# A change to a kernel

A Trainium2 kernel in raw Bass. Each change is traced through the code before it is run; then its result is given, and at the end why.

## The inputs

From the reference program:

~~~python
D_MODEL = 1024
BATCH = 1
SEQ = 1024
DEPTH = 1
GLA_HEADS = 4
GLA_V = D_MODEL // 2
GLA_DV = GLA_V // GLA_HEADS
GLA_DK = GLA_DV // 2
GLA_QK = GLA_HEADS * GLA_DK
GLA_GATE_RANK = 16
GLA_GATE_NORMALIZER = 16.0
HGRN_HEADS = 4
HGRN_V = D_MODEL - GLA_V
HGRN_DV = HGRN_V // HGRN_HEADS
HGRN_DK = 128
HGRN_K = HGRN_HEADS * HGRN_DK
MIX_WIDTH = GLA_V + HGRN_V
CHUNK = 64
D_FF = 4 * D_MODEL
N_MOD = 6
EPS = 1e-6
IN_SPLITS = (GLA_QK, GLA_QK, GLA_V, GLA_GATE_RANK, GLA_V,
             HGRN_K, HGRN_K, HGRN_V, HGRN_V)
IN_WIDTH = sum(IN_SPLITS)
IN_OFFSETS = [int(o) for o in np.cumsum(IN_SPLITS)[:-1]]
kernel_name = "hymba_style_gla_hgrn2_adaln_layer"
_drawn_inputs = setup_inputs
def setup_inputs(seed: int = 0) -> dict:
    key = jax.random.key(seed)
    ks = jax.random.split(key, 14)
    nrm = jax.random.normal
    f32 = jnp.float32
    return {
        "x": nrm(ks[0], (BATCH, SEQ, D_MODEL), f32),
        "c": nrm(ks[1], (BATCH, D_MODEL), f32),
        "w_ada": nrm(ks[2], (DEPTH, D_MODEL, N_MOD * D_MODEL), f32) * (D_MODEL ** -0.5),
        "b_ada": nrm(ks[3], (DEPTH, N_MOD * D_MODEL), f32) * 0.02,
        "w_in": nrm(ks[4], (DEPTH, D_MODEL, IN_WIDTH), f32) * (D_MODEL ** -0.5),
        "gla_gate_w2": nrm(ks[5], (DEPTH, GLA_GATE_RANK, GLA_QK), f32) * (GLA_GATE_RANK ** -0.5),
        "gla_gate_b2": nrm(ks[6], (DEPTH, GLA_QK), f32) * 0.02,
        "gla_norm_g": 1.0 + 0.02 * nrm(ks[7], (DEPTH, GLA_DV), f32),
        "hgrn_lb_logits": nrm(ks[8], (DEPTH + 1, HGRN_K), f32) * 0.1,
        "hgrn_norm_g": 1.0 + 0.02 * nrm(ks[9], (DEPTH, HGRN_DV), f32),
        "w_out": nrm(ks[10], (DEPTH, MIX_WIDTH, D_MODEL), f32) * (MIX_WIDTH ** -0.5),
        "w_mlp1": nrm(ks[11], (DEPTH, D_MODEL, D_FF), f32) * (D_MODEL ** -0.5),
        "w_mlp2": nrm(ks[12], (DEPTH, D_FF, D_MODEL), f32) * (D_FF ** -0.5),
        "final_norm_g": 1.0 + 0.02 * nrm(ks[13], (D_MODEL,), f32),
    }
def setup_inputs(seed=0):
    import zlib
    import numpy as np
    out = dict(_drawn_inputs(seed))
    spreads = {}
    factors = {'gla_gate_b2': 8.0,
     'gla_norm_g': 8.0,
     'hgrn_lb_logits': 8.0,
     'hgrn_norm_g': 8.0,
     'final_norm_g': 2.838}
    for name, (base, spread) in spreads.items():
        noise = np.random.default_rng([zlib.crc32(name.encode()), seed]).standard_normal(out[name].shape)
        drawn = base * np.exp(spread * noise) if base else spread * noise
        out[name] = __import__('jax').numpy.asarray(drawn.astype(out[name].dtype))
    for name, factor in factors.items():
        out[name] = (out[name] * factor).astype(out[name].dtype)
    return out
~~~

## The kernel

This version passes the check below. Parts that the changes do not touch are left out, as marked.

~~~python
from contextlib import ExitStack
import concourse.bass as bass
from concourse import mybir
F32 = mybir.dt.float32
F32R = mybir.dt.float32r
U8 = mybir.dt.uint8
U32 = mybir.dt.uint32
ACT = mybir.ActivationFunctionType
ALU = mybir.AluOpType
P = 128
D = 1024
T = 1024
KT = D // P
HALF = T // 2
CH = 64
NC = T // CH
TT = T // P
DFF = 4 * D
EPS = 1e-6
# ... lines 20 to 25 left out
KH = KT // 2
P1, P2, P3, P4, P5, P6, P7 = range(7)
# ... lines 28 to 31 left out
RING = 7
NORM_BANK = (0, 2, 1, 3) * 4
PLAIN = 16
PER_GROUP = 14
UP_GROUPS = DFF // 512
MLP_GROUPS = 2 * UP_GROUPS
LAST = MLP_GROUPS - 1
PRODUCTS = PLAIN + PER_GROUP * (MLP_GROUPS - 1)
# ... lines 40 to 47 left out
def number_of(g, prod, x):
    return PLAIN + PER_GROUP * (g - 1) + 2 * order_of(g).index(prod) + x
def plain_of(prod):
    half, r = divmod(prod - 7, 4)
    return half, r // 2, r % 2
def low_by_vector(n):
    g, prod, _ = product_at(n)
    return 1 <= g < UP_GROUPS and prod in (P5, P7, P6, P3)
LOW_NUMBER = [sum(low_by_vector(m) == low_by_vector(n) for m in range(n + 1)) for n in range(PRODUCTS)]
DOWN = number_of(UP_GROUPS, P1, 0)
BORDER = (DOWN - 1, DOWN, DOWN + 1)
def first_loaded(n):
    g, prod, x = product_at(n)
    return [(prod, None)] if g == UP_GROUPS - 1 and x == 1 else []
def first_high_at(n):
    parts = {DOWN - 8: (P1,), DOWN - 2: (P5,), DOWN - 1: (P2,), DOWN: (P7,), DOWN + 1: (P6,), DOWN + 2: (P3, P4)}.get(n, ())
    return [(i, part) for i in parts for part in range(2)] + (first_loaded(n - 3) if n > 3 else [])
def first_low_at(n):
    parts = {DOWN - 7: (P1,), DOWN - 2: (P5,), DOWN - 1: (P2,), DOWN + 1: (P7,), DOWN + 2: (P6,),
             DOWN + 3: (P3, P4)}.get(n, ())
    return [(i, part) for i in parts for part in range(2)] + (first_loaded(n - 4) if n > 4 else [])
FIRST_HIGH = [what for n in range(PRODUCTS) for what in first_high_at(n)]
FIRST_LOW = [what for n in range(PRODUCTS) for what in first_low_at(n)]
def sum_number(g, kind, x):
    if g == LAST:
        at = {"S3": 2 * x, "S2": 2 * x + 1, "S1": 4 + x, "S4": 6 + x}[kind]
    else:
        at = {"S1": x, "S3": 2 + 2 * x, "S2": 3 + 2 * x, "S4": 6 + x}[kind]
    return 8 * (g - 1) + at + 1
def operand_number(fill, prod):
    return (P5, P7, P6, P4).index(prod) + 1 if fill == 0 else 4 + 7 * (fill - 1) + MID_ORDER.index(prod) + 1
# ... lines 79 to 84 stand in the diff
    if own == "P":
        s[0] += [("z", 0, 0, 2), ("z", 0, 1, 3)]
    if prev == "P":
        s[0] += [("v", 1, 0, 0), ("k", 0, 0, 1)]
        s[1] += [("up", q, 0, q) for q in range(4)]
        s[2] += [("sc", 0, 0, 0), ("sc", 1, 0, 1), ("v", 1, 1, 2), ("k", 0, 1, 3)]
        s[3] += [("o", 0, 0, 2), ("o", 1, 0, 3), ("sc", 0, 1, 0), ("sc", 1, 1, 1)]
        s[4] += [("up", 4, 1, 0), ("up", 5, 1, 1), ("ss", 0, 0, 2), ("ss", 1, 0, 3)]
# ... lines 93 to 133 left out
def update_chunks(prev, q):
    per = 2 if prev == "P" else 4
    first = 2 * per * (q // 2) + q % 2
# ... lines 137 to 145 left out
ADA_SLOT = [(0, 1, 2, 3, 4, 5, 7, 8)[n % 8] if n < 16 else n % 6 if n < 32 else (2, 3, 6)[(n - 32) % 3] for n in range(48)]
def hybrid_layer(nc, x, c, w_ada, b_ada, w_in, gate_w2, gate_b2, gla_g, lb_logits, hgrn_g, w_out, w1, w2,
                 final_g, out):
    steps = {name: attention_steps(*kinds) for name, kinds in GROUPS.items()}
    with ExitStack() as ctx:
        sem = lambda name: ctx.enter_context(nc.semaphore(name))
        bank = lambda name: ctx.enter_context(nc.psum_tensor(name, [P, HALF], F32))
        def at(name, kb, shape, dt=F32):
            return nc.alloc_sbuf_tensor_at(name, shape, dt, offset=int((17 + kb) * 1024))
        xT = at("xT", 0, [P, KT, T])
# ... lines 156 to 172 left out
        acc = [at(f"acc{q}", 188.5 + 2 * q, [P, HALF]) for q in range(4)]
        x_again = [at(f"x_again{i}", 196.5 + 2 * i, [P, HALF]) for i in range(2)]
        squares_end = at("squares_end", 64, [P, 4, HALF])
        out_stage = at("out_stage", 96, [P, TT, D])
# ... lines 177 to 201 left out
        gain = at("gain", 196.5, [P, D])
        fin = at("fin", 200.5, [P, TT, 4])
# ... lines 204 to 210 left out
        ident = at("ident", 203, [P, P])
# ... lines 212 to 214 left out
        mod = at("mod", 206, [P, 48])
# ... lines 216 to 223 left out
        UB = [bank(f"unit_bank{i}") for i in range(4)]
        SB = [bank(f"small_bank{i}") for i in range(4)]
        rows_loaded, gain_loaded = sem("rows_loaded"), sem("gain_loaded")
# ... lines 227 to 231 left out
        squared, rms, diag_ready = sem("squared"), sem("rms"), sem("diag_ready")
        squares2, sum2, rms_ready = sem("squares2"), sem("sum2"), sem("rms_ready")
        ada_added, ada_sum = sem("ada_added"), sem("ada_sum")
        scaled_x, normalised, modulated = sem("scaled_x"), sem("normalised"), sem("modulated")
# ... lines 236 to 240 left out
        filled = {k: sem(f"{k}_filled") for k in ("rows", "x", "stat", "ada", "z", "v", "k", "sc", "up", "o", "ss", "y")}
        read = {"rows": sem("cols_ready"), "x": sem("xT_ready"), "stat": sem("stat_ln"), "ada": sem("mod_ready"),
# ... lines 243 to 262 left out
        bank_read = {i: sem(f"bank_read{i}") for i in op_place}
# ... lines 264 to 266 left out
        acc_added = sem("acc_added")
        y_sum = sem("y_sum")
        stored = sem("stored")
        def tok(t, half):
            return t[:, half * HALF:(half + 1) * HALF]
        def row(t, k):
            return t[:, k] if isinstance(k, int) else t[:, bass.ds(k, 1)].rearrange("p a b -> p (a b)")
        def col(t, j):
            return t[:, j:j + 1] if isinstance(j, int) else t[:, bass.ds(j, 1)]
# ... lines 276 to 285 left out
        def tile_of(g, x, mi):
            return 4 * (g % 2) + 2 * x + mi
        def place_of(g, x):
            return (g // 2 if g < UP_GROUPS else BLOCK_ORDER[(g - UP_GROUPS) // 2]), 2 * (g % 2) + x
        MB = [[UB[2], UB[1], UB[0], UB[3]], [SB[0], SB[3], SB[1], SB[2]]]
        OB = (UB[2], UB[0], UB[3], UB[1])
        def mlp_bank(x, prod):
            if prod >= 7:
                half, mi, _ = plain_of(prod)
                return MB[x][PLAIN_BANK[mi, half]][:, :]
            return MB[x][BANK[prod]][:, :]
        def nth(g, x, prod=None):
            return 2 * (g - (prod in (P1, P5, P7))) + x + 1
# ... lines 299 to 306 left out
        def h_place(half, k):
            return (((P1, P2), (P6, P3))[half][k // KH], k % KH)
        def groups(e, group):
            group("P0", 0, None)
            group("P1", 1, None)
            group("H0", 2, 0)
            with e.Fori(1, 4) as h:
# ... lines 314 to 320 stand in the diff
        def split_source(n):
            g, prod, x = product_at(n)
            if prod >= 7:
                return quarter[x][(prod - 7) % 4][:, :, :]
            i = {P1: 0, P2: 1, P4: 3, P6: 0}.get(prod)
            return (wr_full[n % RING] if i is None else quarter[x][i])[:, :, :]
        def wait_ada(e, n):
# ... lines 328 to 331 left out
        def _(sp):
            def load_x(t):
                sp.dma_start(x_stage[t][:, :], x[0, t * P:(t + 1) * P, :]).then_inc(x_loaded[t], 16)
            def load_unit(u, slot, w, r, q):
                if not isinstance(u, int) or u >= 2:
                    sp.wait_ge(wlo_ready, u - 1)
                src = w[0, bass.ds(r, D), bass.ds(q, P)].rearrange("(k p) m -> p k m", p=P)
                sp.dma_start(raw[slot][:, :, :], src).then_inc(raw_loaded[slot], 16)
            def load_ada(n):
# ... lines 341 to 344 left out
                if n == 34:
                    sp.wait_ge(filled["z"], 4)
                g, k, h = ada_piece(n)
                if g == 0:
                    src = w_ada[0, k * P:(k + 1) * P, 0:2 * D].rearrange("p (a n) -> p a n", a=2)
                    sp.dma_start(ada_slots[slot][:, :].rearrange("p (a n) -> p a n", a=2),
                                 src[:, :, h * (D // 2):(h + 1) * (D // 2)]).then_inc(ada_loaded[slot], 16)
# ... lines 352 to 389 left out
            def load_quarter(g, pr, i):
# ... lines 391 to 402 left out
                mi, kh = divmod(i, 2)
# ... lines 404 to 434 left out
            for v in range(4, OUT_HALVES):
                load_out(v)
                if v == 11:
                    sp.wait_ge(unit_read[0], U_MLP)
                    sp.dma_start(x_dram[:, :, 0:HALF], xT[:, :, 0:HALF]).then_inc(x_spilled, 16)
            sp.wait_ge(unit_read[1], U_MLP)
            sp.dma_start(x_dram[:, :, HALF:T], xT[:, :, HALF:T]).then_inc(x_spilled, 16)
            for g in range(MLP_GROUPS):
                up, swap = g < UP_GROUPS - 1, g >= UP_GROUPS - 1 and g % 2 == 1 and g < LAST
                more = g < LAST
                if g == LAST - 1:
                    sp.wait_ge(x_added, 2 * KT)
                    sp.dma_start(gain[:, :], final_g.rearrange("(a n) -> a n", a=1).broadcast_to([P, D])
                                 ).then_inc(gain_loaded, 16)
# ... lines 449 to 475 left out
                if swap:
                    load_operand(g, P6)
                if g == 0:
                    for pr in range(2):
                        store_hidden(g, pr, P2)
# ... lines 481 to 485 left out
                if up:
                    for pr in range(2):
                        for i in (P5, P6, P7):
# ... lines 489 to 491 left out
                if up:
                    for pr in range(2):
                        for i in (P2, P4) if g else (P4,):
                            store_hidden(g, pr, i)
                if swap:
                    load_operand(g, P4)
                if UP_GROUPS + 1 <= g < UP_GROUPS + 5:
# ... lines 499 to 508 stand in the diff
        @block.gpsimd
        def _(pool):
            def low(u, slot):
                pool.wait_ge(whi_ready, u + 1)
                pool.tensor_tensor(w_lo[slot][:, :, :], raw[slot][:, :, :], w_hi[slot][:, :, :].bitcast(F32),
                                   ALU.subtract).then_inc(wlo_ready, 1)
            pool.memset(ones[:, :], 1.0).then_inc(consts, 1)
            pool.memset(ident[:, :], 0.0).then_inc(consts, 1)
# ... lines 517 to 519 left out
            pool.affine_select(out=ident[:, :], in_=ident[:, :], compare_op=ALU.not_equal, fill=1.0, base=0,
# ... lines 521 to 527 left out
            pool.memset(eps, EPS).then_inc(consts, 1)
            pool.memset(one, 1.0).then_inc(consts, 1)
            def low_tiles(n, full, hi, lo, half, tiles):
# ... lines 531 to 552 left out
            def hidden_sums(n):
# ... lines 554 to 563 left out
                if g < UP_GROUPS and (prod == P4 or prod >= 7 and plain_of(prod) == (1, 1, 1)):
                    pool.wait_ge(hid_ready[P2], nth(g, x))
                    pool.wait_ge(hid_ready[P6], nth(g, x))
                    if g:
                        pool.wait_ge(staged[P4], 32 * g)
                    pool.tensor_tensor(hid[x][P4][:, :], hid[x][P2][:, :], hid[x][P6][:, :], ALU.subtract
                                       ).then_inc(hid_ready[P4], 1)
            for v in range(OUT_HALVES - 1):
# ... lines 572 to 576 left out
                pool.tensor_tensor(tok(t1, v // KT), tok(t1, v // KT), squares[:, v % 4, :], ALU.add).then_inc(sum2, 1)
# ... lines 578 to 585 left out
        def _(act):
# ... lines 587 to 607 left out
            def modulate(dst, k, half, shift, scale):
                act.activation(tok(dst[:, k], half), tok(dst[:, k], half), ACT.Identity, bias=col(mod, shift + k),
                               scale=col(mod, scale + k)).then_inc(modulated, 1)
            def square_x(t):
# ... lines 612 to 614 left out
                act.activation(flat(squares[:, 2 * (t % 2):2 * (t % 2) + 2, :]), x_stage[t][:, :], ACT.Square,
                               accum_out=x_stat[:, t:t + 1]).then_inc(squared, 1)
# ... lines 617 to 876 left out
            def first_group(n):
                g, prod, x = product_at(n)
                half, mi, kh = plain_of(prod)
# ... lines 880 to 884 left out
                act.activation(hid[x][kind][:, :], mlp_bank(x, prod), ACT.Relu).then_inc(bank_read[freed], 1)
                act.wait_ge(bank_read[freed], nth(0, x))
                act.activation(hid[x][kind][:, :], hid[x][kind][:, :], ACT.Square
                               ).then_inc(b12_ready if kind == "B12" else hid_ready[kind], 1)
            def up_product(n):
                g, prod, x = product_at(n)
                h = hid[x]
                if prod == P1:
                    act.wait_ge(prod_done, n + 1)
                    if g > 1:
                        act.wait_ge(bank_read[P6], nth(g - 1, x))
                    else:
                        act.wait_ge(filled["stat"], 2)
                    act.activation(p1_sb[x][:, :], mlp_bank(x, P1), ACT.Copy).then_inc(bank_read[P1], 1)
                if prod == P2:
                    act.wait_ge(prod_done, n + 1)
                    act.wait_ge(staged[P1], 32 * g)
                    act.wait_ge(hid_ready[P5], nth(g - 1, x))
                    act.activation(h[P1][:, :], mlp_bank(x, P2), ACT.Relu).then_inc(bank_read[P2], 1)
                    act.wait_ge(bank_read[P2], nth(g, x))
                    act.activation(h[P1][:, :], h[P1][:, :], ACT.Square).then_inc(hid_ready[P1], 1)
            def hidden_of(n):
                g, prod, x = product_at(n)
                h = hid[x]
                if prod == P6:
                    act.wait_ge(bank_read[P6], nth(g, x))
                    relu_squared(h[P3][:, :], h[P3][:, :], hid_ready[P3])
                if prod == P3:
                    act.wait_ge(bank_read[P3], nth(g, x))
                    relu_squared(h["B12"][:, :], h["B12"][:, :], b12_ready)
                if prod == P4:
                    act.wait_ge(bank_read[P4], nth(g, x))
                    relu_squared(h[P2][:, :], h[P2][:, :], hid_ready[P2])
            def first_operands(n):
# ... lines 919 to 931 left out
                if n == 18:
                    act.wait_ge(t_full, 4)
                    act.wait_ge(op_ready, operand_number(0, P6))
                    high_operand(P4)
            def first_down(n):
                for i, part in first_high_at(n):
                    high_first(i, part)
# ... lines 939 to 941 left out
            for n in range(PRODUCTS):
                g, prod, x = product_at(n)
                if 0 < g < UP_GROUPS:
                    up_product(n)
                if n + RING < PRODUCTS and n not in BORDER:
                    high_weights(n + RING)
                if g == 0:
                    for done in {6: (1, 3), 7: (5, 7), 9: (9,), 11: (11,), 13: (13,), 15: (15,)}.get(n, ()):
                        first_group(done)
                if 0 < g < UP_GROUPS:
                    hidden_of(n)
                first_operands(n)
                first_down(n)
                if n == BORDER[-1]:
                    for later in BORDER:
                        high_weights(later + RING)
                if n >= 5 and fills_after(n - 5):
# ... lines 959 to 976 stand in the diff
                return pe.matmul(out_ap, left, right, start=start, stop=stop)
            def half_unit(u, j, half, hi, lo, ready=None, tiles=range(KT)):
                dst = UB[(2 * j + half) % 4]
                if tiles[0] == 0:
                    if not isinstance(u, int) or u >= 2:
                        pe.wait_ge(unit_read[half], u - 1)
                    pe.wait_ge(wlo_ready, u + 1)
                for k in tiles:
# ... lines 985 to 987 left out
                    ah, al = tok(hi[:, k], half), tok(lo[:, k], half)
                    product(dst[:, :], wh, ah, k == 0, False)
                    product(dst[:, :], wh, al, False, False)
                    mm = product(dst[:, :], wl, ah, False, k == KT - 1)
                if tiles[-1] == KT - 1:
                    mm.then_inc(unit_filled[half], 1)
            def split_ready(use):
                def ready(k, half):
                    if use == 0:
                        pe.wait_ge(lo_dve, 8 * (k // 4) + 4 * half + k % 4 + 1)
                    elif k % 2:
# ... lines 999 to 1002 left out
            def turn(src, b):
                for i, tile in enumerate(src):
                    mm = pe.transpose(SB[b][:, i * P:(i + 1) * P], tile, ident[:, :])
                return mm
            def ada(g, q, b):
                pe.wait_ge(ada_added, 8 * (q // 2 + 1) if g == 0 else 16 * (g + 1))
                turn([ada_acc[:, (4 * q + j) * P:(4 * q + j + 1) * P] for j in range(4)], b).then_inc(filled["ada"], 1)
            def step(prev, p, gi, u0):
# ... lines 1011 to 1013 left out
                if kind == "z":
                    pe.wait_ge(unit_read[half], 1)
                    mm = product(SB[b][:, :], w2s[:, gi * P:(gi + 1) * P], tok(glr, half))
                elif kind == "v":
# ... lines 1018 to 1021 left out
                    mm = turn([vT[which][:, t * P:(t + 1) * P] for t in range(4 * half, 4 * half + 4)], b)
                elif kind == "k":
                    pe.wait_ge(k_end_ready, gi)
                    mm = turn([k_end[:, t * P:(t + 1) * P] for t in range(4 * half, 4 * half + 4)], b)
                else:
                    at_n = split_number(prev, which, half)
                    if at_n is None:
                        pe.wait_ge(o_squared, before("o", gi) + n + 1)
                        mm = product(SB[b][:, :], ones[:, :], stat[:, which, :])
                    else:
                        pe.wait_ge(sq_lo_ready, before("split", gi) + at_n + 1)
                        product(SB[b][:, :], ones_r[:, :], sq_hi[:, which, :], True, False)
                        mm = product(SB[b][:, :], ones_r[:, :], sq_lo[:, which, :], False, True)
                mm.then_inc(filled[kind], 1)
            def rows_of(prev, which):
                return slice(CH * which, CH * which + CH) if prev == "P" else slice(0, P)
            def scores(prev, pieces, gi):
                pe.wait_ge(k_rel_ready, gi)
                pe.wait_ge(q_rel_ready, gi)
                for i in range(4):
                    for _, which, half, b, _ in pieces:
                        mine = rows_of(prev, which)
                        t = slice((4 * half + i) * P, (4 * half + i + 1) * P)
                        mm = product(SB[b][:, i * P:(i + 1) * P], k_rel[mine, t], q_rel[mine, t])
                        if i == 3:
                            mm.then_inc(filled["sc"], 1)
            def updates(prev, pieces, gi):
                width = 2 if prev == "P" else 1
                for _, _, half, _, _ in pieces:
                    pe.wait_ge(read["k"], before("k", gi) + half + 1)
                    pe.wait_ge(read["v"], before("v", gi) + (half + 1 if prev == "P" else 0))
                chunks = [update_chunks(prev, which) for _, which, _, _, _ in pieces]
                for place in range(len(chunks[0])):
                    for mine, (_, which, half, b, _) in zip(chunks, pieces):
                        if place < len(mine):
                            n = mine[place]
                            r = slice(CH * (n % 2), CH * (n % 2) + CH)
                            dst = SB[b][:, place * P * width:(place + 1) * P * width]
                            mm = product(dst, k_nat[r, (n // 2) % 4, :], v_nat[r, 0:width, n // 2, :])
                            if place == len(mine) - 1:
                                mm.then_inc(filled["up"], 1)
            def outputs(prev, pieces, gi):
# ... lines 1064 to 1073 left out
                for c in range(8):
                    for _, which, half, b, _ in pieces:
                        n = 8 * half + c
                        mine = rows_of(prev, which)
                        mm = pe.matmul(SB[b][:, c * CH:(c + 1) * CH], state[mine, n, :], q_cum[mine, n * CH:(n + 1) * CH],
# ... lines 1079 to 1097 left out
            for n in range(2 * TT):
# ... lines 1099 to 1107 left out
                for i in range(4):
                    mm = product(UB[NORM_BANK[n]][:, i * P:(i + 1) * P],
# ... lines 1110 to 1158 left out
            def out_unit(v):
                half, m = divmod(v, KT)
                dst = OB[v % 4][:, :]
# ... lines 1162 to 1167 left out
                for k in range(KT):
# ... lines 1169 to 1174 left out
                    mm = product(dst, wl, ah, False, k == KT - 1)
                mm.then_inc(unit_filled[half], 1)
            for v in range(OUT_HALVES):
                out_unit(v)
                if v == KT:
                    pe.wait_ge(read["o"], before("o", 7))
                    pe.wait_ge(read["ss"], before("ss", 7))
                    pe.wait_ge(sum2, KT + 1)
                    token_sums(0)
            def last_sums():
# ... lines 1185 to 1187 left out
                product(SB[3][:, :], ones[:, :], squares[:, (OUT_HALVES - 1) % 4, :], False, True).then_inc(filled["stat"], 1)
            def mlp_product(n, tiles=range(KH)):
                g, prod, x = product_at(n)
                slot = n % RING
                dst = mlp_bank(x, prod)
                half, mi, kh = plain_of(prod) if prod >= 7 else (0, 0, 0)
                if tiles[0] == 0:
                    wait_low(pe, n)
                    if prod >= 7:
                        if n in (0, 2):
                            pe.wait_ge(unit_read[1], out_done(12 + n))
                        if n == 8:
                            pe.wait_ge(unit_read[1], U_MLP)
                        if n in (6, 14):
                            pe.wait_ge(h_scaled, KT * (1 + n // 8))
                    elif prod == P2:
                        pe.wait_ge(bank_read[P1], nth(g, x, P1))
                    elif prod == P3:
                        pe.wait_ge(bank_read[P5], nth(g, x, P5))
                    elif prod == P4:
                        pe.wait_ge(bank_read[P7], nth(g, x, P7))
                    else:
                        pe.wait_ge(bank_read[{P1: P2, P5: P3, P7: P4, P6: P6}[prod]], nth(g - 1, x))
                    if x == 0 and g == 1 and prod in (P5, P7, P6, P4):
                        pe.wait_ge(op_ready, operand_number(0, prod))
                    if x == 0 and g == UP_GROUPS:
                        pe.wait_ge(first_lo, max(FIRST_LOW.index((prod, part)) + 1 for part in (None, 0, 1)))
                    elif x == 0 and g > UP_GROUPS and g % 2 == 0:
                        pe.wait_ge(op_ready, operand_number((g - UP_GROUPS) // 2, prod))
                source = prod if prod < 7 else h_place(half, KH * kh)[0]
                for k in tiles:
                    if prod >= 7 and x == 0 and mi == 0:
                        pe.wait_ge(h_low, KT * half + KH * kh + k + 1)
                    wh, wl = wr_hi[slot][:, k, :], wr_lo[slot][:, k, :]
                    ah, al = op_hi[source][:, k, :], op_lo[source][:, k, :]
                    opens = k == 0 and (prod in (P1, P5, P6, P7) or prod >= 7 and kh == 0)
                    pe.matmul(dst, wh, ah, start=opens, stop=False, skip_group_check=True)
                    pe.matmul(dst, wh, al, start=False, stop=False, skip_group_check=True)
# ... lines 1226 to 1255 stand in the diff
                dve.wait_ge(split_hi, n)
                dve.tensor_tensor(tok(lo[:, k], half), tok(full[:, k], half), tok(hi[:, k], half).bitcast(F32),
                                  ALU.subtract).then_inc(lo_dve, 1)
            def add_ada(n):
                g, k, h = ada_piece(n)
                wait_ada(dve, n)
                src, acc = ada_slots[ADA_SLOT[n]][:, :], ada_acc[:, h * D:(h + 1) * D]
                if k == 0:
                    if g:
                        dve.wait_ge(filled["ada"], 4 * g)
                    dve.tensor_scalar(acc, src, col(cond, k), None, ALU.mult).then_inc(ada_added, 1)
                else:
                    dve.wait_ge(ada_added, n if g == 0 else n - 1)
                    dve.scalar_tensor_tensor(acc, src, col(cond, k), acc, ALU.mult, ALU.add).then_inc(ada_added, 1)
            def finish_ada(g, q, b):
                n = 4 * g + q
                at_ = 8 * (q % 2) + 4 * (q // 2) if g == 0 else 16 * g + 4 * q
                dst = mod[:, at_:at_ + 4]
                dve.wait_ge(filled["ada"], n + 1)
                dve.tensor_reduce(dst, SB[b][:, :].rearrange("p (a n) -> p a n", a=4), mybir.AxisListType.X, ALU.add
                                  ).then_inc(ada_sum, 1)
                dve.wait_ge(ada_sum, n + 1)
                dve.scalar_tensor_tensor(dst, dst, 1.0 if at_ in (8, 12, 32, 36) else 0.0, cols[:, at_:at_ + 4],
                                         ALU.add, ALU.add).then_inc(read["ada"], 1)
            chain = [0]
            def then(ins, wait=True):
                ins.then_inc(setup, 1)
                chain[0] += 1
                if wait:
                    dve.wait_ge(setup, chain[0])
            def copy_x(t):
                for j in range(2):
                    dve.wait_ge(filled["x"], 2 * t + j + 1)
                    dve.tensor_copy(xT[:, 4 * j:4 * j + 4, t * P:(t + 1) * P],
                                    SB[j][:, :].rearrange("p (a b) -> p a b", a=4)).then_inc(read["x"], 1)
            for t in range(2):
                copy_x(t)
            dve.wait_ge(filled["rows"], 1)
            dve.tensor_copy(cols[:, :], SB[2][:, 0:ROWS]).then_inc(read["rows"], 1)
            dve.wait_ge(read["rows"], 1)
# ... lines 1296 to 1310 left out
            dve.wait_ge(rms, 1)
# ... lines 1312 to 1324 left out
            def modulate_late(half, k):
                dve.tensor_scalar(tok(a_full[:, k], half), tok(a_full[:, k], half), col(mod, 8 + k), col(mod, k),
                                  ALU.mult, ALU.add).then_inc(modulated_late, 1)
# ... lines 1328 to 1363 left out
            def group(name, gi, h):
# ... lines 1365 to 1370 left out
                def read_out(slot):
                    for p in s[slot]:
# ... lines 1373 to 1416 left out
                        else:
# ... lines 1418 to 1420 left out
                            dst = tok(row(mixed, head), half)
# ... lines 1422 to 1430 left out
                def gate(u, n, head, half=None, place=None):
# ... lines 1432 to 1437 left out
                    dst = row(mixed, head) if half is None else tok(row(mixed, head), half)
# ... lines 1439 to 1533 left out
            for v in range(OUT_HALVES):
                half, m = divmod(v, KT)
                dve.wait_ge(unit_filled[half], out_done(v))
                dst = tok(xT[:, m], half)
# ... lines 1538 to 1550 left out
            def weight_sum(n, prod, kind):
                g, _, x = product_at(n)
                q = quarter[x]
                dst = q[0] if kind == "S2" else wr_full[number_of(g, prod, x) % RING]
# ... lines 1555 to 1594 left out
            def first_operands(n):
# ... lines 1596 to 1608 left out
                if n == 7:
                    dve.wait_ge(h_low, 2 * KT)
                    for j in range(KH):
                        ins = dve.scalar_tensor_tensor(op_full[P7][:, j, :], h1[:, KH + j, :], shift_gap[:, j:j + 1],
                                                       h1[:, j, :], ALU.add, ALU.subtract)
                    ins.then_inc(t_full, 1)
                if n == 8:
                    low_operand(P5, 0)
                    dve.wait_ge(t_full, 2)
                    for j in range(KH):
                        ins = dve.scalar_tensor_tensor(h0[:, j, :], h0[:, j, :], col(mod, 24 + j), op_full[P7][:, j, :],
                                                       ALU.add, ALU.add)
                    ins.then_inc(t_full, 1)
                if n == 10:
                    dve.wait_ge(t_full, 3)
                    for j in range(KH):
                        ins = dve.scalar_tensor_tensor(op_full[P4][:, j, :], h0[:, KH + j, :], col(mod, 24 + KH + j),
# ... lines 1626 to 1633 left out
            def up_product(n):
# ... lines 1635 to 1638 left out
                if prod == P5:
                    dve.wait_ge(bank_read[P1], nth(g, x, P1))
                    dve.tensor_tensor(p57[x][:, :], b, p1_sb[x][:, :], ALU.add).then_inc(bank_read[P5], 1)
                if prod == P7:
                    dve.wait_ge(bank_read[P5], nth(g, x, P5))
                    dve.tensor_tensor(p57[x][:, :], b, p57[x][:, :], ALU.add).then_inc(bank_read[P7], 1)
                if prod == P6:
                    dve.tensor_tensor(u2[x][:, :], b, p1_sb[x][:, :], ALU.add).then_inc(c22_ready, 1)
                    dve.wait_ge(bank_read[P7], nth(g, x, P7))
                    dve.wait_ge(staged[P3], 32 * g)
                    dve.wait_ge(hid_ready[P7], nth(g - 1, x))
                    dve.tensor_tensor(h[P3][:, :], b, p57[x][:, :], ALU.add).then_inc(bank_read[P6], 1)
                if prod == P3:
                    dve.wait_ge(c22_ready, nth(g - 1, x))
                    dve.wait_ge(hid_ready[P7], nth(g - 1, x))
                    dve.tensor_tensor(h["B12"][:, :], b, u2[x][:, :], ALU.add).then_inc(bank_read[P3], 1)
                if prod == P4:
                    dve.wait_ge(staged[P2], 32 * g)
                    dve.wait_ge(hid_ready[P4], nth(g - 1, x))
                    dve.tensor_tensor(h[P2][:, :], b, u2[x][:, :], ALU.add).then_inc(bank_read[P4], 1)
            def hidden_sums(n):
                g, prod, x = product_at(n)
                if g < UP_GROUPS and (prod == P3 or prod >= 7 and plain_of(prod) == (1, 1, 1)):
                    h = hid[x]
                    dve.wait_ge(b12_ready, nth(g, x))
                    dve.wait_ge(hid_ready[P1], nth(g, x))
                    dve.wait_ge(hid_ready[P3], nth(g, x))
                    if g:
                        dve.wait_ge(staged[P5], 32 * g)
                        dve.wait_ge(staged[P6], 32 * g)
                        dve.wait_ge(hid_ready[P4], nth(g - 1, x))
                    dve.tensor_tensor(h[P5][:, :], h["B12"][:, :], h[P1][:, :], ALU.subtract).then_inc(hid_ready[P5], 1)
                    if g < UP_GROUPS - 1:
                        second_sum(g, x)
            def second_sum(g, x):
                h = hid[x]
                dve.wait_ge(hid_ready[P5], nth(g, x))
                dve.tensor_tensor(h[P6][:, :], h[P3][:, :], h[P5][:, :], ALU.subtract).then_inc(hid_ready[P6], 1)
            def low_first(i, part):
                dve.wait_ge(first_hi, FIRST_HIGH.index((i, part)) + 1)
                if part is None:
                    dve.tensor_tensor(flat(op_lo[i][:, 0:2, :]), flat(op_full[i][:, 0:2, :]),
                                      flat(op_hi[i][:, 0:2, :]).bitcast(F32), ALU.subtract).then_inc(first_lo, 1)
                else:
                    dve.tensor_tensor(op_lo[i][:, 2 + part, :], hid[part][i][:, :], op_hi[i][:, 2 + part, :].bitcast(F32),
                                      ALU.subtract).then_inc(first_lo, 1)
            def first_down(n):
                for i, part in first_low_at(n):
                    low_first(i, part)
            def down_product(n):
                g, prod, x = product_at(n)
                q = place_of(g, x)[1]
# ... lines 1691 to 1697 stand in the diff
                    dve.scalar_tensor_tensor(dst, src, col(mod, 40 + tile), dst, ALU.mult, ALU.add).then_inc(sem_, 1)
                if prod == P1:
                    if first:
                        dve.tensor_copy(acc[q][:, :], b).then_inc(done, 1)
                    else:
                        dve.wait_ge(bank_read[P6], nth(g - 2, x))
                        dve.tensor_tensor(acc[q][:, :], b, acc[q][:, :], ALU.add).then_inc(done, 1)
                elif prod == P6:
                    dve.wait_ge(bank_read[P1], nth(g, x, P1))
                    dve.tensor_tensor(acc[q][:, :], b, acc[q][:, :], ALU.add).then_inc(done, 1)
                elif first and prod != P7:
                    for i in op_place:
                        dve.wait_ge(hid_ready[i], nth(UP_GROUPS - 1, 1) if i in (P1, P3, P5, P7) or g > UP_GROUPS
                                    or prod in (P3, P4) else nth(UP_GROUPS - 1, 0))
                    dve.wait_ge(first_lo, sum(len(first_low_at(before_)) for before_ in range(n)))
                    dve.tensor_scalar(tok(xT[:, m], half), b, col(mod, 40 + m), None, ALU.mult).then_inc(done, 1)
                else:
                    if first:
                        dve.wait_ge(bank_read[P5], nth(g, x, P5))
                    elif prod == P5 and g < LAST:
                        dve.wait_ge(bank_read[P7], nth(g - 2, x, P7))
                    elif g == LAST and prod == P5:
                        dve.wait_ge(bank_read[P7], nth(g, x, P7))
                    elif prod == P7 and g < LAST:
                        dve.wait_ge(bank_read[P5], nth(g, x, P5))
                    else:
# ... lines 1724 to 1744 stand in the diff
                    return
                i = 4 * t + (1, 4, 7, 10).index(at_)
                m, half = x_tile(i), i % 2
                if at_ == 1:
                    for prod in (P2, P3, P4, P5, P7):
                        dve.wait_ge(bank_read[prod], nth(UP_GROUPS + 1 + t, 1, prod))
                dst = tok(xT[:, m], half)
                dve.wait_ge(x_again_loaded[i % 2], 16 * (i // 2 + 1))
                dve.tensor_tensor(dst, dst, x_again[i % 2][:, :], ALU.add).then_inc(x_added, 1)
            def mlp_step(n):
                g, prod, x = product_at(n)
                if n + RING < PRODUCTS and n not in BORDER:
                    weight_sums(n + RING)
                if 0 < g < UP_GROUPS:
                    up_product(n)
                elif g >= UP_GROUPS:
                    down_product(n)
                if n + RING - 1 < PRODUCTS:
# ... lines 1763 to 1766 left out
                if n == DOWN - 2:
                    hidden_sums(n - 1)
                if n == DOWN - 1:
                    for x in range(2):
                        second_sum(g, x)
                first_down(n)
                if n == BORDER[-1]:
# ... lines 1774 to 1801 stand in the diff
def kernel(**inputs):
    import numpy as _np
    import concourse.bacc as _bacc
    from concourse import mybir as _mybir
    from concourse.bass_utils import run_bass_kernel_spmd as _run
    nc = _bacc.Bacc("TRN2", target_bir_lowering=False, num_devices=1)
    arrays, args = {}, []
# ... lines 1809 to 1812 left out
    for i, (shape, dtype) in enumerate(_OUTS):
# ... lines 1814 to 1818 left out
~~~

## The check

Each version is built for the chip and then run in the instruction-level simulator with its race detector on. The run must end, and the outputs must be finite and agree with the reference within bounds. A version can fail by a data race, a semaphore race, a deadlock, NaN or inf, wrong values, a read of memory that it has not written, or a refusal by the build. The simulator fills memory that was never written with NaN and refuses most reads of bytes that still belong to an earlier tile.

## Change 1, to the kernel above

~~~diff
--- before.py
+++ after.py
@@ -79,6 +79,9 @@
 def fills_after(n):
     g, prod, x = product_at(n)
     return x == 1 and g > UP_GROUPS and g % 2 == 1 and g < LAST
+Y_ORDER = [(t, 0) for t in range(4, 8)] + [(t, j) for t in range(4) for j in range(2)] + [(t, 1) for t in range(4, 8)]
+CLOSING_AT = ({0: ((0, 0),), 1: ((0, 1), (0, 2)), 2: ((1, 0), (1, 1)), 3: ((1, 2),)},
+              {4: ((0, 0),), 5: ((0, 1),), 6: ((0, 2),), 7: ((1, 0), (1, 1)), 8: ((1, 2),)})
 R_ADA, R_C, R_LB, R_GG, R_GH, R_B2, ROWS = 0, 48, 56, 64, 65, 66, 68
 def attention_steps(own, prev):
     s = [[] for _ in range(8)]
@@ -314,7 +317,11 @@
                 group("H1", h + 2, h)
             group("G", 6, None)
         def y_bank(t, j):
-            return (MB[0][0], MB[0][1], MB[0][3], MB[1][0], MB[1][1], MB[1][3])[2 * (t % 3) + j][:, :]
+            if t >= 4:
+                return (MB[0][0], MB[1][0], MB[0][1], MB[1][1])[t - 4][:, :]
+            return MB[j][(3, 0, 1, 3)[t]][:, :]
+        def squares_done(t, j):
+            return TT + Y_ORDER.index((t, j)) + 1
         def ada_piece(n):
             g, q = divmod(n, 16)
             return (g, q % 8, q // 8) if g == 0 else (g, q // 2, q % 2)
@@ -499,10 +506,15 @@
                     for n in range(2):
                         load_x_again(4 * (g - UP_GROUPS - 1) + n)
             for t in range(TT - 1):
-                sp.wait_ge(read["y"], 2 * (t + 1))
+                sp.wait_ge(read["y"], 4 + 2 * (t + 1) if t < 6 else 17)
+                if t == 6:
+                    sp.wait_ge(normalised, 2 * TT + 1)
                 sp.dma_start(out[0, t * P:(t + 1) * P, :], out_stage[:, t, :]).then_inc(stored, 16)
-            for j in range(2):
-                sp.wait_ge(read["y"], 2 * TT - 1 + j)
+            for j in (1, 0):
+                if j:
+                    sp.wait_ge(read["y"], 18)
+                else:
+                    sp.wait_ge(normalised, 2 * TT + 2)
                 sp.dma_start(out[0, D - P:D, j * HALF:(j + 1) * HALF],
                              out_stage[:, TT - 1, j * HALF:(j + 1) * HALF]).then_inc(stored, 16)
             sp.wait_ge(stored, 16 * (TT + 1))
@@ -959,18 +971,24 @@
                     g, prod, x = product_at(n - 5)
                     act.wait_ge(op_loaded[prod], 16 * ((g + 1 - UP_GROUPS) // 2 + 1))
                     high_operand(prod)
-            for t in range(TT + 1):
-                if t < TT:
-                    for j in range(2):
-                        if t >= 2:
-                            act.wait_ge(squared, TT + 2 * t + j - 3)
-                        act.wait_ge(filled["y"], 2 * t + j + 1)
-                        act.activation(squares_end[:, 2 * (t % 2) + j, :], y_bank(t, j), ACT.Square, accum_out=fin[:, t, j:j + 1]
-                                       ).then_inc(squared, 1)
-                if t > 0:
-                    act.wait_ge(y_sum, t)
+            for n, (t, j) in enumerate(Y_ORDER):
+                if n >= 4:
+                    act.wait_ge(squared, TT + n - 3)
+                act.wait_ge(filled["y"], n + 1)
+                act.activation(squares_end[:, n % 4, :], y_bank(t, j), ACT.Square, accum_out=fin[:, t, j:j + 1]
+                               ).then_inc(squared, 1)
+                if j and 1 <= t <= 4:
+                    act.wait_ge(y_sum, t + 1)
                     act.activation(fin[:, t - 1, 3:4], fin[:, t - 1, 2:3], ACT.Sqrt, bias=eps, scale=1.0 / D
                                    ).then_inc(rms, 1)
+                if j and t >= 4:
+                    act.wait_ge(squared, squares_done(t, j))
+                    act.activation(fin[:, t, 3:4], fin[:, t, 1:2], ACT.Sqrt, bias=fin[:, t, 2:3], scale=1.0 / D
+                                   ).then_inc(rms, 1)
+            for t in (6, 7):
+                act.wait_ge(rms_ready, 2 + t + 1)
+                act.activation(out_stage[:, t, 0:HALF], out_stage[:, t, 0:HALF], ACT.Copy, scale=fin[:, t, 3:4]
+                               ).then_inc(normalised, 1)
         @block.tensor
         def _(pe):
             def product(out_ap, left, right, start=True, stop=True):
@@ -1226,30 +1244,54 @@
                     mm = pe.matmul(dst, wl, ah, start=False, stop=k == KH - 1, skip_group_check=True)
                 if tiles[-1] == KH - 1:
                     mm.then_inc(prod_done, 1)
-            def turn_back(t):
-                if t in (0, 4):
-                    pe.wait_ge(acc_added, 11 if t == 0 else 12)
-                    for prod in (P2, P4, P6) if t == 0 else (P5, P7, P3):
-                        pe.wait_ge(bank_read[prod], nth(LAST, 1, prod))
+            def turn_back(t, j, tiles=range(4)):
+                for i in tiles:
+                    mm = pe.transpose(y_bank(t, j)[:, i * P:(i + 1) * P], xT[:, 4 * j + i, t * P:(t + 1) * P], ident[:, :])
+                return mm
+            def turn_first(t):
+                if t == 4:
+                    pe.wait_ge(acc_added, 6)
+                pe.wait_ge(bank_read[P2 if t < 6 else P6], nth(LAST, t % 2))
+                turn_back(t, 0).then_inc(filled["y"], 1)
+            def turn_both(t):
+                if t == 0:
+                    pe.wait_ge(acc_added, 11)
+                    for prod in (P2, P4):
+                        pe.wait_ge(bank_read[prod], nth(LAST, 1))
+                elif t < 3:
+                    pe.wait_ge(read["y"], 2 * t)
+                    pe.wait_ge(squared, squares_done(2 * t + 3, 0))
+                else:
+                    pe.wait_ge(read["y"], 4 + 2)
                 for j in range(2):
-                    if t >= 3:
-                        pe.wait_ge(read["y"], 2 * (t - 3) + j + 1)
-                    for i in range(4):
-                        mm = pe.transpose(y_bank(t, j)[:, i * P:(i + 1) * P], xT[:, 4 * j + i, t * P:(t + 1) * P],
-                                          ident[:, :])
-                    mm.then_inc(filled["y"], 1)
+                    turn_back(t, j).then_inc(filled["y"], 1)
             mlp_product(0)
             last_sums()
-            for n in range(1, PRODUCTS - 4):
+            for n in range(1, PRODUCTS - 6):
+                mlp_product(n)
+            for t in range(4, TT):
+                turn_first(t)
+            for n in range(PRODUCTS - 6, PRODUCTS - 4):
                 mlp_product(n)
             for t in range(3):
                 mlp_product(PRODUCTS - 4 + t)
-                turn_back(t)
+                turn_both(t)
             mlp_product(PRODUCTS - 1, range(2))
-            turn_back(3)
+            turn_both(3)
             mlp_product(PRODUCTS - 1, range(2, KH))
-            for t in range(4, TT):
-                turn_back(t)
+            pe.wait_ge(acc_added, 12)
+            for prod in (P5, P7):
+                pe.wait_ge(bank_read[prod], nth(LAST, 1, prod))
+            pe.wait_ge(bank_read[P3], nth(LAST, 0))
+            pe.wait_ge(read["y"], 4 + 4)
+            for t in (4, 5):
+                turn_back(t, 1, (0, 1, 3))
+            pe.wait_ge(bank_read[P3], nth(LAST, 1))
+            for t in (4, 5):
+                turn_back(t, 1, (2,)).then_inc(filled["y"], 1)
+            pe.wait_ge(read["y"], 4 + 6)
+            for t in (6, 7):
+                turn_back(t, 1).then_inc(filled["y"], 1)
         @block.vector
         def _(dve):
             def split_low(n, full, hi, lo, half, k):
@@ -1691,7 +1733,7 @@
                 b, done = mlp_bank(x, prod), bank_read[prod]
                 m = tile_of(g, x, 0 if prod in (P2, P3) else 1)
                 half = 0 if prod in (P2, P4) else 1
-                first, closes = g < UP_GROUPS + 2, g >= LAST - 1
+                first = g < UP_GROUPS + 2
                 dve.wait_ge(prod_done, n + 1)
                 def add_to(tile, half, src, sem_):
                     dst = tok(xT[:, tile], half)
@@ -1724,21 +1766,26 @@
                         dve.wait_ge(done, nth(g - 2, x, prod))
                     if g > UP_GROUPS + 2:
                         dve.wait_ge(x_added, 4 * min(g - UP_GROUPS - 2, 4))
-                    if g == LAST and prod in (P5, P7):
+                    if g == LAST and prod == P5:
                         dve.wait_ge(acc_added, 3 * nth(1, x))
-                    if closes and prod == P3:
-                        dve.wait_ge(acc_added, 3 * nth(g - LAST + 1, x) - 2)
-                    if closes and prod == P4:
-                        dve.wait_ge(acc_added, 3 * nth(g - LAST + 1, x) - 1)
+                    if g == LAST and prod == P3:
+                        dve.wait_ge(acc_added, 3 * nth(1, x) - 2)
+                    if g == LAST and prod == P4:
+                        dve.wait_ge(acc_added, 3 * nth(1, x) - 1)
                     add_to(m, half, b, done)
-                if prod == P6 and closes:
-                    dve.wait_ge(bank_read[P6], nth(g, x))
-                    dve.wait_ge(bank_read[P3], nth(g - 2, x))
-                    add_to(tile_of(g, x, 0), 1, acc[q][:, :], acc_added)
-                    dve.wait_ge(bank_read[P4], nth(g - 2, x))
-                    add_to(tile_of(g, x, 1), 0, acc[q][:, :], acc_added)
-                    dve.wait_ge(bank_read[P7], nth(g - 2 if g == LAST else g, x, P7))
-                    add_to(tile_of(g, x, 1), 1, acc[q][:, :], acc_added)
+            def closing_add(g, x, part):
+                q = place_of(g, x)[1]
+                mi, half = ((0, 1), (1, 0), (1, 1))[part]
+                done_of = g - 2 if g == LAST else g
+                dve.wait_ge(bank_read[P6], nth(g, x))
+                if part < 2:
+                    dve.wait_ge(bank_read[(P3, P4)[part]], nth(done_of, x))
+                else:
+                    dve.wait_ge(bank_read[P5], nth(done_of, x, P5))
+                    dve.wait_ge(bank_read[P7], nth(g, x, P7))
+                tile = tile_of(g, x, mi)
+                dst = tok(xT[:, tile], half)
+                dve.scalar_tensor_tensor(dst, acc[q][:, :], col(mod, 40 + tile), dst, ALU.mult, ALU.add).then_inc(acc_added, 1)
             def add_x_again(n):
                 t, at_ = divmod(n - number_of(UP_GROUPS + 2, P1, 0), PER_GROUP)
                 if not 0 <= t < 4 or at_ not in (1, 4, 7, 10):
@@ -1774,28 +1821,50 @@
                     for later in BORDER:
                         weight_sums(later + RING)
                 add_x_again(n)
+                for i in range(2):
+                    for x, part in CLOSING_AT[i].get(n - number_of(LAST, P1, 0), ()):
+                        closing_add(LAST - 1 + i, x, part)
                 if n >= 6 and fills_after(n - 6):
                     g, prod, x = product_at(n - 6)
                     low_operand(prod, (g + 1 - UP_GROUPS) // 2)
-            def last_norm(tiles):
-                for t in tiles:
-                    if t < TT:
-                        dve.wait_ge(squared, TT + 2 * t + 2)
-                        dve.tensor_tensor(fin[:, t, 2:3], fin[:, t, 0:1], fin[:, t, 1:2], ALU.add).then_inc(y_sum, 1)
-                    if t > 0:
-                        dve.wait_ge(rms, t + 1)
-                        then(dve.reciprocal(fin[:, t - 1, 3:4], fin[:, t - 1, 3:4]))
-                        if t == 1:
-                            dve.wait_ge(gain_loaded, 16)
-                        for j in range(2):
-                            cols_ = slice(j * HALF, (j + 1) * HALF)
-                            dve.scalar_tensor_tensor(out_stage[:, t - 1, cols_], y_bank(t - 1, j), fin[:, t - 1, 3:4],
-                                                     gain[:, cols_], ALU.mult, ALU.mult).then_inc(read["y"], 1)
+            def first_columns(t):
+                dve.wait_ge(filled["y"], Y_ORDER.index((t, 0)) + 1)
+                dve.wait_ge(gain_loaded, 16)
+                dve.tensor_tensor(out_stage[:, t, 0:HALF], y_bank(t, 0), gain[:, 0:HALF], ALU.mult).then_inc(read["y"], 1)
+            def first_squares():
+                dve.wait_ge(squared, squares_done(7, 0))
+                dve.tensor_scalar(fin[:, 4:TT, 2:3], fin[:, 4:TT, 0:1], 1.0 / D, EPS, ALU.mult, ALU.add).then_inc(y_sum, 1)
+            def square_sum(t):
+                dve.wait_ge(squared, squares_done(t, 1))
+                dve.tensor_tensor(fin[:, t, 2:3], fin[:, t, 0:1], fin[:, t, 1:2], ALU.add).then_inc(y_sum, 1)
+            def last_norm(t):
+                dve.wait_ge(rms, t + 2)
+                dve.reciprocal(fin[:, t, 3:4], fin[:, t, 3:4]).then_inc(rms_ready, 1)
+                dve.wait_ge(rms_ready, 2 + t + 1)
+                for j in range(2) if t < 4 else (1,):
+                    cols_ = slice(j * HALF, (j + 1) * HALF)
+                    dve.scalar_tensor_tensor(out_stage[:, t, cols_], y_bank(t, j), fin[:, t, 3:4], gain[:, cols_],
+                                             ALU.mult, ALU.mult).then_inc(read["y"], 1)
+                if t in (4, 5):
+                    dve.wait_ge(read["y"], Y_ORDER.index((t, 0)) + 1)
+                    dve.tensor_scalar(out_stage[:, t, 0:HALF], out_stage[:, t, 0:HALF], fin[:, t, 3:4], None, ALU.mult
+                                      ).then_inc(read["y"], 1)
             for n in range(PRODUCTS - 1):
                 mlp_step(n)
-            last_norm(range(3))
+                if PRODUCTS - 6 <= n < PRODUCTS - 4:
+                    for t in range(2):
+                        first_columns(4 + 2 * (n - PRODUCTS + 6) + t)
+                if n == PRODUCTS - 4:
+                    first_squares()
+            square_sum(0)
+            square_sum(1)
+            last_norm(0)
+            square_sum(2)
+            last_norm(1)
             mlp_step(PRODUCTS - 1)
-            last_norm(range(3, TT + 1))
+            square_sum(3)
+            for t in range(2, TT):
+                last_norm(t)
 _INS = ['x', 'c', 'w_ada', 'b_ada', 'w_in', 'gla_gate_w2', 'gla_gate_b2', 'gla_norm_g', 'hgrn_lb_logits',
         'hgrn_norm_g', 'w_out', 'w_mlp1', 'w_mlp2', 'final_norm_g']
 _OUTS = [((1, T, D), 'float32')]
~~~

### Trace

1. The diff, hunk by hunk.
- `Y_ORDER`, `CLOSING_AT`: order of the final transposes; places of the twelve acc additions in LAST.
- `y_bank`, `squares_done`: t 4..7 use MB[0][0], MB[1][0], MB[0][1], MB[1][1] for both halves; t 0..3 use bank index 3, 0, 1, 3 of MB[j].
- SP: store thresholds on `read["y"]` and `normalised`.
- ACT: twelve-step square and sqrt loop plus two ACT scalings; touches `squares_end`, `fin`, `out_stage`, `squared`, `rms`, `normalised`.
- PE: `turn_first`, `turn_both`, split second halves.
- DVE: `closes` replaced by `closing_add`; `first_columns`, `first_squares`, `square_sum`, a new `last_norm`; touches `y_sum`, `rms_ready`, `read["y"]`, `acc_added`.

2. Order inside LAST. `order_of` is left out, so it is bounded by waits. `P5` waits for `bank_read[P7]` of LAST and `P3` waits on PE for `bank_read[P5]`, so P5 precedes P3. The first closing of LAST sits after step 4 and needs P6 of x 0. `turn_first` runs after offset 7 and needs P2 of x 1. P4 with x 1 waits `acc_added` 3*4-1 = 11, and addition 11, (1,1), stands after step 7, so P4 must be at 8 or later. P1, P7, P6, P2 in 0..7, then P4, P5, P3, fits everything.

3. `closing_add` counts. LAST-1 gives 1..6 at offsets 0..3. LAST gives 7 at 4, 8 at 5, 9 at 6, 10 and 11 at 7, 12 at 8. P4 x 0 waits 8, P4 x 1 waits 11, P5 waits 9 and 12, P3 waits 7 and 10. All are issued earlier on DVE.

4. Does P7 of LAST lose an ordering when its `acc_added` wait goes? Its tile is mi 1, half 1. It still waits `done` at `nth(g - 2, x, prod)`, and P7 of group 13 waited for P5 of group 13. The closing with part 2 then waits for `bank_read[P5]` of 13 and `bank_read[P7]` of LAST. P5 of LAST waits for the closing. The writers are chained. Part 0 waits P3 of 13 and part 1 waits P4 of 13; for LAST-1 they wait for group 14's own products. Closed.

5. `turn_first(4..7)` reads xT tiles 0..3, half 1. Of the down products and closing additions, only those of even groups write these; group 14's P3, P5, P7 are waited for by the closings and `acc_added` 6 follows. Destinations: bank index 0 after P2 of x = t % 2, index 1 after P6. `BANK` is left out; P1/P2, P5/P3, P7/P4, P6 are the four sharing sets. The old y banks 0, 1, 3 excluded P5/P3, and the new waits need P2 = 0, P6 = 1, P4 = 3. The printed lines cannot confirm which of P6 and P4 has 1.

6. `turn_both(0)`: tiles 0..7 half 0 need parts 1 of both groups (11 covers (1,1)), P2 and P4 of LAST. Bank index 3 is free after P4. `turn_both(1)`: bank 0 after `read["y"]` 2 and squares of (5,0), so t 4 and 5 are consumed. `turn_both(2)`: 4 and (7,0). `turn_both(3)`: bank 3 after `read["y"]` 6, that is t 0 normalised; its squares precede through `square_sum(0)`.

7. Second halves. Tiles 4, 5, 7 half 1 are taken first: P3 x 0 (tile 4), P5 and P7 (tiles 5 and 7), and `acc_added` 12. Tile 6 needs P3 x 1, which is waited for before `(2,)`. Banks: t 4, 5 wait 8, the end of t 1 in bank 0; t 6, 7 wait 10, the end of t 2 in bank 1. Correct.

8. Fill order on PE: (4,0)..(7,0), (0,0), (0,1) ... (3,1), (4,1)..(7,1), equal to `Y_ORDER`. ACT waits n+1. Slot reuse: `squared` TT+n-3 is the completion of n-4. `y_sum`: first_squares 1, square_sum(t) t+2; ACT at (t,1) waits t+1 for token t-1. `rms`: the sqrt of t raises it to t+2 from 1, the base that `dve.wait_ge(rms, 1)` shows; at t = 7 it is 9. All match `last_norm`.

9. Can the engines wait in a ring? PE in `turn_first`, after offset 7, waits for DVE step 7 at the latest, which needs offset 7 only. DVE `first_columns(4)` after step 8 needs fills already issued by PE. PE's last product is issued before `turn_both(3)` only in part; that transpose needs `last_norm(0)`, which needs rms 2, thus the square of (1,1) and y_sum 2. DVE issues `square_sum(0)` before it. `mlp_step(PRODUCTS - 1)` comes after `last_norm(1)`, and rms 3 needs the square of (2,1), filled by `turn_both(2)` before the partial product. `last_norm(3)` needs rms 5, after the square of (4,1), whose transposes need P3 x 1, already read by the last step. No ring.

10. `read["y"]`: 4 first columns, two each for t 0..3 to 12, t 4 to 14, t 5 to 16, t 6 is 17, t 7 is 18. SP waits 6, 8, 10, 12, 14, 16, 17, 18. `stored` totals seven plus two, 16*9. ACT scaling of t 6, 7 waits `rms_ready` 9 and 10. The base 2 of `rms_ready` and 2*TT of `normalised` come from left-out lines. A count of `2 * TT` fits `for n in range(2 * TT)` in the norm phase.

11. Is ACT's read of `out_stage[:, 6, 0:HALF]` ordered after DVE's `first_columns(6)`? PE waited `read["y"]` 4 in `turn_both(2)`, then filled banks whose count ACT awaited. Ordered. The DVE scaling of t 4, 5 has its own `read["y"]` wait. `gain_loaded` is waited before each read of gain, and its load follows x_added 16.

12. New simultaneous access: `first_columns(t)` waits only for `filled["y"]`, while ACT squares the same bank `y_bank(t, 0)` after the same fill. Both are reads, so the data cannot be wrong by ordering alone, but the Trainium skill's PSUM page says that reads against reads in one bank and quadrant collide. DVE gets there only after product offset 8, twelve 512-column matmuls after the fills. At roughly 216 ns each that is about 2.6 µs, against about 0.6 µs per square; t 6, 7 come one product later still. In time the squares of 4 and 5 are most likely finished, although no semaphore says so. A detector that flags unordered read pairs would object; one that needs a write or true overlap in time would not.

13. Earlier writes to overlaid SBUF. `squares_end` (64..72) is now written before P4 of LAST has run, and `out_stage` rows 4 and 5 (112..120) while P4 x 1, P5 and P3 remain, rows 6 and 7 (120..128) while P5 and P3 remain. The operands' and weights' places are left out, so whether 64..72 and 112..128 hold P4, P5 or P3 operands cannot be decided. For operands of finished products the order holds: DVE has waited on `prod_done`, and ACT's fill follows them on PE.

14. Operands: the ACT bias `fin[:, t, 2:3]` is a [P,1] fp32; DVE takes one PSUM input and one SBUF gain. Legal.

15. Every counted chain closes. The riskiest new access is the DVE read of `y_bank(t, 0)` beside the ACT square; the bank's reuse is closed by `pe.wait_ge(squared, squares_done(2 * t + 3, 0))` with `read["y"]`, while the read pair itself rests on timing. Second is the unseen overlay. The forecast is a pass, with a race as the main alternative.

Verdict before the run: it passes the check (chance of passing: 66 in 100).

### Result

The version failed with a data race.

~~~text
PsumBankConflict: PSUM bank conflict (core 0): DVE READ(unit_bank2) and the earlier Activation READ(unit_bank2) both use PSUM bank 2, partitions 0-31, and nothing orders them: the earlier instruction is Activation instruction #789 and engine DVE is only synchronized with Activation instructions through #783.
Prior Instruction I-3561 : ACT Activation wait:S[y_filled]>=1 out=[dt.float32@squares_end_133_set:[[2048, 128], [1, 512]], dt.float32@fin_180_set+16:[[32, 128], [1, 1]]] in=[dt.float32@unit_bank2_set:[[512, 128], [1, 512]], 0, 1, 0] func=ActivationFunctionType.Square  update:S[squared]++1
Current Instruction I-11993 : DVE TensorTensor wait:S[gain_loaded]>=16 out=[dt.float32@out_stage_134_set+4096:[[8192, 128], [1, 512]]] in=[dt.float32@unit_bank2_set:[[512, 128], [1, 512]], dt.float32@gain_179_set:[[1024, 128], [1, 512]]] op=AluOpType.mult  update:S[y_ready]++1
~~~

## Trying a fix

Step 12 names this pair: Activation #789 is the Square of `y_bank(4, 0)`, which is `unit_bank2`, and the DVE read is the multiply in `first_columns(4)`, synchronized only through #783. DVE must wait for that square's `squared` count.

~~~diff
--- before.py
+++ after.py
@@ -1829,5 +1829,5 @@
                     low_operand(prod, (g + 1 - UP_GROUPS) // 2)
             def first_columns(t):
-                dve.wait_ge(filled["y"], Y_ORDER.index((t, 0)) + 1)
+                dve.wait_ge(squared, squares_done(t, 0))
                 dve.wait_ge(gain_loaded, 16)
                 dve.tensor_tensor(out_stage[:, t, 0:HALF], y_bank(t, 0), gain[:, 0:HALF], ALU.mult).then_inc(read["y"], 1)
~~~

Each square waits for its fill, so its `squared` count orders both the transposes and the ACT read before the DVE read, for all four tokens. Those squares need only fills that PE issues after offset 7, so no ring arises. `last_norm` already follows the squares through `rms`. The main risk is a second fault hidden behind this one, such as the early `out_stage` writes over unseen operand places. Chance of passing: 82 in 100.

The patched version passed the check.

The pass confirms that the added wait cures the fault and that the check found no second race behind it; the patched version was not run on a chip. It gives up only the unordered overlap of the two reads. The try's "DVE must wait" is too strong, since the square could wait for the multiply instead. The forecast's "need only fills" is false: the squares also follow the product loop of ACT. Parts of that loop's work are left out, so that no ring arises is shown by the run and not by the printed lines alone. The `squared` wait in `turn_both` is now redundant, since the `read["y"]` counts beside it already follow those squares.

## Why change 1 failed

The rule that decides is on the Trainium skill's PSUM page: two engines that access one bank and quadrant at once collide, reads against reads included, so they need an order. Before the change the Vector read stood in `last_norm`, behind `rms` and the squares that fed it.

On a chip the pair is equally unordered. A real overlap raises PSUM_COLLISION and mostly returns wrong data, by that page.

The trace in hindsight. Step 12 found the exact pair and the PSUM rule, then let timing decide: "In time the squares of 4 and 5 are most likely finished, although no semaphore says so." It allowed for a detector that needs a write or an overlap in time. The message faults the pair because "nothing orders them", so elapsed time could not close the step.

Its count of twelve matmuls was right. By the PE loop bounds, offset 8 is the first product after `turn_first`, and a product is four tiles of three matmuls. The time it gives them is an estimate, and it sets no order between the square and the multiply. Its clause "the data cannot be wrong by ordering alone" misleads, because reads left unordered may overlap, and colliding reads mostly return wrong data.

Step 15 then named this access as the riskiest and still forecast a pass. The wait it quotes, `pe.wait_ge(squared, squares_done(2 * t + 3, 0))`, stands on PE before later transposes and does nothing for the Vector read already issued. Step 11 checked `out_stage` and `gain`, not the bank. Step 1 miscounts the ACT loop as twelve steps: `Y_ORDER` has sixteen entries. That slip has no part in the race.

Step 13 could not decide the overlay of `squares_end` and `out_stage` from the printed lines. The patched version passed with those early writes, so they raised no fault in the check.

To carry over. When a change moves one engine's access to a PSUM bank, look for an order through semaphores, direct or by a chain, against each access by another engine to the same bank and quadrant, reads included. A shared wait on the fill, or matmuls that take time in between, does not order them.
